# A change to a kernel

A Trainium2 kernel in raw Bass. Each change is traced through the code before it is run; then its result is given, and at the end why.

## The inputs

From the reference program:

~~~python
D_MODEL = 1024
BATCH = 1
SEQ = 1024
DEPTH = 2
DEC_BATCH = 8
DEC_SEQ = 4
PAST_LEN = 2048
PAGE_SIZE = 128
N_MIXERS = 4
GROUP_W = D_MODEL // N_MIXERS
HEAD_DIM = 64
N_HEADS = GROUP_W // HEAD_DIM
CONV_W = 3
DIL_PAIRS = ((128, 1), (512, 4), (2048, 16))
DIL_BLOCK = 128
MAX_WINDOW = 2048
DSA_TOPK = 256
DSA_QBLOCK = 128
IDX_HEADS = 4
IDX_DIM = 32
CHUNK = 128
GMLP_GROUPS = 4
ROPE_THETA = 500000.0
ROPE_FRAC = 4
D_FF = -(-8 * D_MODEL // (3 * 256)) * 256
EPS = 1e-6
SPLIT_SIZES = (GROUP_W,) * 9 + (IDX_HEADS * IDX_DIM, IDX_DIM, IDX_HEADS) + (GROUP_W,) * 2
PROJ_COLS = sum(SPLIT_SIZES)
ATTN_SCALE = HEAD_DIM ** -0.5
kernel_name = "hymba_conv_dilated_dsa_gmlp_step"
_drawn_inputs = setup_inputs
def setup_inputs(seed: int = 0) -> dict:
    key = jax.random.key(seed)
    ks = jax.random.split(key, 24)
    n_pages = PAST_LEN // PAGE_SIZE
    n_pool = (5 * DEC_BATCH * n_pages) // 4
    wb = min(MAX_WINDOW, PAST_LEN)
    def nrm(k, shape, s=1.0):
        return s * jax.random.normal(k, shape, jnp.float32)
    perm = jax.random.permutation(ks[8], n_pool)
    page_table = perm[:DEC_BATCH * n_pages].reshape(DEC_BATCH, n_pages).astype(jnp.int32)
    return {
        "x_prompt": nrm(ks[0], (BATCH, SEQ, D_MODEL)),
        "x_sample": nrm(ks[1], (DEC_BATCH, DEC_SEQ, D_MODEL)),
        "cache_conv_a": nrm(ks[2], (DEPTH, DEC_BATCH, CONV_W - 1, GROUP_W)),
        "cache_k_b": nrm(ks[3], (DEPTH, DEC_BATCH, wb, N_HEADS, HEAD_DIM)),
        "cache_v_b": nrm(ks[4], (DEPTH, DEC_BATCH, wb, N_HEADS, HEAD_DIM)),
        "cache_k_c": nrm(ks[5], (DEPTH, n_pool, PAGE_SIZE, N_HEADS, HEAD_DIM)),
        "cache_v_c": nrm(ks[6], (DEPTH, n_pool, PAGE_SIZE, N_HEADS, HEAD_DIM)),
        "cache_kidx_c": nrm(ks[7], (DEPTH, n_pool, PAGE_SIZE, IDX_DIM)),
        "page_table": page_table,
        "w_in": nrm(ks[9], (DEPTH, D_MODEL, PROJ_COLS), D_MODEL ** -0.5),
        "conv_w_a": nrm(ks[10], (DEPTH, CONV_W, GROUP_W), 0.5),
        "ln_g_d": 1.0 + nrm(ks[11], (DEPTH, GROUP_W), 0.05),
        "ln_b_d": nrm(ks[12], (DEPTH, GROUP_W), 0.02),
        "w_s_d": nrm(ks[13], (DEPTH, GMLP_GROUPS, CHUNK, CHUNK), CHUNK ** -0.5),
        "b_s_d": 1.0 + nrm(ks[14], (DEPTH, GMLP_GROUPS, CHUNK), 0.1),
        "w_o": nrm(ks[15], (DEPTH, D_MODEL, D_MODEL), D_MODEL ** -0.5),
        "w_gate": nrm(ks[16], (DEPTH, D_MODEL, D_FF), D_MODEL ** -0.5),
        "w_up": nrm(ks[17], (DEPTH, D_MODEL, D_FF), D_MODEL ** -0.5),
        "w_down": nrm(ks[18], (DEPTH, D_FF, D_MODEL), D_FF ** -0.5),
        "g_pre_mix": 1.0 + nrm(ks[19], (DEPTH, D_MODEL), 0.05),
        "g_post_mix": 1.0 + nrm(ks[20], (DEPTH, D_MODEL), 0.05),
        "g_pre_ffn": 1.0 + nrm(ks[21], (DEPTH, D_MODEL), 0.05),
        "g_post_ffn": 1.0 + nrm(ks[22], (DEPTH, D_MODEL), 0.05),
    }
def setup_inputs(seed=0):
    import zlib
    import numpy as np
    out = dict(_drawn_inputs(seed))
    spreads = {}
    factors = {'ln_b_d': 2.872}
    for name, (base, spread) in spreads.items():
        noise = np.random.default_rng([zlib.crc32(name.encode()), seed]).standard_normal(out[name].shape)
        drawn = base * np.exp(spread * noise) if base else spread * noise
        out[name] = __import__('jax').numpy.asarray(drawn.astype(out[name].dtype))
    for name, factor in factors.items():
        out[name] = (out[name] * factor).astype(out[name].dtype)
    return out
~~~

## The kernel

This version passes the check below. Parts that the changes do not touch are left out, as marked.

~~~python
from contextlib import ExitStack, contextmanager
import numpy as np
import concourse.bass as bass
from concourse import mybir
ALU = mybir.AluOpType
ACT = mybir.ActivationFunctionType
AX = mybir.AxisListType
F32 = mybir.dt.float32
BF16 = mybir.dt.bfloat16
I32 = mybir.dt.int32
F32R = mybir.dt.float32r
P = 128
D = 1024
DEPTH = 2
SEQ = 1024
DB, DT = 8, 4
# ... lines 17 to 24 left out
FF = 2816
# ... lines 26 to 29 left out
SLOTS = [7, 6, 3, 2, "s", 5, 4]
N_COUNTED = 4
MASKED = ["s", 7, 6, 5, 4, 3, 2]
KC = D // P
FC = FF // P
NS = DB * DT
TILES = SEQ // P + 1
PT = SEQ // P
T = SEQ + NS
TH = T // 3
# ... lines 40 to 61 left out
def tok(n):
    return P if n < PT else NS
def cols(n):
    return slice(n * P, n * P + tok(n))
# ... lines 66 to 127 left out
        c.nc, c.io, c.tag = nc, io, ""
# ... lines 129 to 162 left out
        c.ps = es.enter_context(nc.psum_tensor("ps", [P, NBANK, 512], F32))
        c.xpark = nc.dram_tensor("xpark", (P, KC * T), F32, kind="Internal").ap()
        c.apark = nc.dram_tensor("apark", (P, FC * T), F32, kind="Internal").ap()
        c.ident = sb("ident", [P, P])
        c.ones = sb("ones", [P, P])
        c.eps = sb("eps", [P, 1])
# ... lines 169 to 172 left out
        c.xT = sb("xT", [P, KC, T])
        c.act_at = nc.sbuf_base
        c.act_hi = sb("act_hi", [P, KC, T], F32R)
        c.hT = nc.alloc_sbuf_tensor_at("hT", [P, KC, T], F32, offset=c.act_at)
        c.m_at = nc.sbuf_base
# ... lines 178 to 193 left out
def load_x(c, st):
    nc, io, ps, xT, hT = c.nc, c.io, c.ps, c.xT, c.hT
# ... lines 196 to 211 left out
    with nc.Block() as block:
# ... lines 213 to 303 left out
        def _(dve):
# ... lines 305 to 320 left out
            for q in range(4):
                rows = slice(32 * q, 32 * q + 32)
# ... lines 323 to 347 left out
def early_buffers(c, sem):
    at = [PAGES_AT]
    def place(name, shape):
        t = c.nc.alloc_sbuf_tensor_at(name, shape, F32, offset=at[0])
        at[0] += 4 * int(np.prod(shape[1:]))
        return t
# ... lines 354 to 364 left out
    c.gains = c.nc.alloc_sbuf_tensor_at("gains", [P, 4, KC], F32, offset=GAINS_AT)
# ... lines 366 to 378 left out
    for dst, name in ((c.causal[:, :], "causal"), (c.rep_heads[:, :], "rep_heads"), (c.sum_heads[:, :], "sum_heads"), (c.new_ok[:, :], "new_ok"),
                      (c.bounds[:, :, :].rearrange("p q r -> p (q r)"), "count_bounds")):
# ... lines 381 to 401 left out
def mix_in(c, st):
    nc, io, ps, hT, l = c.nc, c.io, c.ps, c.hT, c.l
# ... lines 404 to 407 left out
    NSTAGE = 4
# ... lines 409 to 447 left out
    rows = {x: NS if x == "s" else P for x in SLOTS}
# ... lines 449 to 478 left out
    NU = len(units)
# ... lines 480 to 487 left out
    NCONST, NLATE = 16 * 6, 16 * 12
    CHUNK_AT = T0 + T1
    SAMPLE_AT = CHUNK_AT + len(chunks)
    SPREAD_AT = SAMPLE_AT + HC + 3
# ... lines 492 to 511 left out
    bank = [i % 2 if i < SPREAD_AT else (0, 1, 5, 6, 7)[(i - SPREAD_AT) % 5] for i in range(NU)]
    turn_bank = [2 if i + TURN_LAG < SPREAD_AT or r % 2 else 4 for r, i in enumerate(roping)]
    turned_before = [max((x for x in range(r) if turn_bank[x] == turn_bank[r]), default=None) for r in range(NTP)]
    before = [max((j for j in range(i) if bank[j] == bank[i]), default=None) for i in range(NU)]
# ... lines 516 to 521 left out
        return sum(units[roping[x]][0] in (IX, CK, BK) for x in range(r) if x % NSTAGE == e)
# ... lines 523 to 528 left out
    with nc.Block() as block:
# ... lines 530 to 580 left out
        def _(pe):
# ... lines 582 to 682 left out
            def gate(x):
# ... lines 684 to 689 left out
                for k in range(2):
                    if tiles[0] < PT:
                        out, bias = ps[:, 3, k * 2 * P:(k + 1) * 2 * P], b_pair[:, k, :, :].rearrange("p n t -> p (n t)")
                    else:
                        out = ps[:, 3, k * 2 * P:k * 2 * P + NS].rearrange("p (b t) -> p b t", b=DB)
                        bias = b_pair[:, k, 0, 0:DT].unsqueeze(1).to_broadcast([2, DB, DT])
# ... lines 696 to 745 left out
        def _(act):
            def unload(i):
                g, n, th = units[i]
                act.wait_ge(proj_done, i + 1)
                if g in ROWS:
# ... lines 751 to 755 left out
                    if i in rope_at:
# ... lines 757 to 762 left out
                        dst = stage[:m, r % NSTAGE, 0:w]
                    else:
                        w = GW
                        dst = c.vn[:m, n, :] if g == DV else c.v["c" if g == CV else "b"][:m, n, :]
# ... lines 767 to 802 left out
            def unturn(r):
# ... lines 804 to 806 left out
                dst = c.mT[:, c.chunk[x]:c.chunk[x] + 2, cols(n)] if g in (CQ, BQ) else c.kT[x][:, :, cols(n)]
# ... lines 808 to 1197 left out
def attend(c, st):
    nc, io, ps, l = c.nc, c.io, c.ps, c.l
# ... lines 1200 to 1214 left out
    S = sb("scores", [P, 2, 2, SEQ])
# ... lines 1216 to 1228 left out
    O_BANK, K_BANK, S_BANK = 4, 5, 7
# ... lines 1230 to 1234 left out
    QB = 4
# ... lines 1236 to 1243 left out
    NSLOT = len(slots)
# ... lines 1245 to 1247 left out
    items = [("k", *it) for it in kitems] + [("v", *it) for it in kitems]
    NQ = NK // QB
# ... lines 1250 to 1258 left out
    def loads_of(i):
        _, x, ci, a, nt, b = items[i]
        dst = slots[i % NSLOT].rearrange("p (t n) -> p t n", t=4)
        src = win[items[i][0]][b]
# ... lines 1263 to 1267 left out
        before = [j for j in range(i % NSLOT, i + 1, NSLOT)]
# ... lines 1269 to 1294 left out
    halves = [(Q, hf, j) for Q in range(NQ) for hf in range(2) for j in range(0, QB, 2)]
# ... lines 1296 to 1315 left out
    for _, todo in waiting:
# ... lines 1317 to 1357 left out
    with nc.Block() as block:
# ... lines 1359 to 1384 left out
        def _(pe):
# ... lines 1386 to 1429 left out
            def quad(Q, hf):
# ... lines 1431 to 1443 left out
                if u and hf and x == "c":
                    pe.wait_ge(q["rep_16"], 1)
                    pe.matmul(ps[:, S_BANK, 0:nt * P], rep_rows_16[:, :], c.mask_s[:, a * P:(a + nt) * P], start=False, stop=True,
                              skip_group_check=True).then_inc(q["qk"], 1)
# ... lines 1448 to 1456 left out
            def turn_probs(g):
# ... lines 1458 to 1465 left out
                bank = K_BANK + g % 2
# ... lines 1467 to 1534 left out
        def _(act):
# ... lines 1536 to 1549 left out
            def copy_keys(i, hf):
                Q, idx, dst, src = keys_of(i, hf)
# ... lines 1552 to 1563 left out
            def copy_probs(g):
                if g % 2:
                    return
                dst, src = probs_of(g)
# ... lines 1568 to 1593 left out
        def _(dve):
            spills = [0]
            def bias_scores(i):
                j, a, w = pieces[i]
                x, n, p = jobs[j]
                N = (n + 1) * P
# ... lines 1600 to 1604 left out
                bias = bias_b[:, SEQ - N + a:SEQ - N + a + w] if x == "b" else c.mask_c[:, mask_at(n)][:, a:a + w]
# ... lines 1606 to 1625 left out
            def copy_keys(i, hf):
                Q, idx, dst, src = keys_of(i + 1, hf)
# ... lines 1628 to 1651 left out
            def copy_probs(g):
                if g % 2 == 0:
                    return
                dst, src = probs_of(g)
# ... lines 1656 to 1675 left out
            def place_queries(x):
# ... lines 1677 to 1680 left out
                for hp in range(2):
                    for hl in range(2):
                        h = 2 * hp + hl
                        rows = slice(64 * hl, 64 * hl + 64)
# ... lines 1685 to 1729 left out
def channel(c, st):
    nc, io, ps, l, xT, mT, hT = c.nc, c.io, c.ps, c.l, c.xT, c.mT, c.hT
    xpark = c.xpark.rearrange("p (k t) -> p k t", k=KC)
    apark = c.apark.rearrange("p (f t) -> p f t", f=FC)
    of = lambda th: slice(th * TH, (th + 1) * TH)
    final = l == DEPTH - 1
    third = lambda a, th: a[:, :, of(th)]
    bank = lambda b: ps[:, b, 0:TH]
    def place(name, at, shape, dt=F32):
        assert at + 4 * int(np.prod(shape[1:])) <= SBUF_END
        return nc.alloc_sbuf_tensor_at(name + c.tag, shape, dt, offset=at)
# ... lines 1741 to 1748 left out
    gains = c.gains
    assert at_scr + 24 * TH <= GAINS_AT
    def y(th, k):
        return y_odd[:, k, :] if th == 1 else y_even[:, k, :] if k < 6 else y_even2[:, k - 6, :]
# ... lines 1753 to 1793 left out
    NQ = 2 * PAIRS
# ... lines 1795 to 1800 left out
    S, R, PB, V = half(0), half(2), half(4), half(6)
# ... lines 1802 to 1812 left out
    far_at = [S5_AT + 4 * FC * TH + 7168, S5_AT + 4 * FC * TH + 7168 + 4 * TH, c.m_at + 30720 + 4 * TH, c.m_at + 8 * TH,
              rest + 4 * FC * TH, rest + 4 * FC * TH + 4 * TH]
    d_hi = [place(f"a_hi{i}", S5_AT + 4 * TH * (6 + i) if i < NEAR else far_at[i - NEAR], [P, TH], F32R) for i in range(FC)]
    far_free = {18: 7 * NQ - 2, 19: 7 * NQ}
    d_lo = place("a_lo", rest, [P, FC, TH], F32R)
    GROUPS = ((0, 8), (8, 14), (14, 22))
    wd_lo_at = [over, S2_AT]
    HI0B_AT = S5_AT + 4 * FC * TH
    wd_hi_at = [(J3_LO_AT, HI0B_AT, HI0B_AT + 3072), tuple(S2_AT + 11264 + 512 * a for a, _ in GROUPS)]
    wd_raw = [place(f"wd_raw{s_}", a, [P, FC, P]) for s_, a in enumerate(wd_lo_at)]
    wd_lo = [place(f"wd_lo{s_}", a, [P, FC, P], F32R) for s_, a in enumerate(wd_lo_at)]
    wd_hi = [[place(f"wd_hi{s_}{g}", at[g], [P, b - a, P], F32R) for g, (a, b) in enumerate(GROUPS)] for s_, at in enumerate(wd_hi_at)]
    sq2, acc2 = place("down_sq", c.m_at + 4224, [P, 2, TH]), place("down_acc", c.m_at + 30720, [P, TH])
    rstd1, rstd2 = c.rstd_y, c.rstd_x
# ... lines 1827 to 1842 stand in the diff
    unit_bank = lambda n: n if n < 7 else (0, 1, 7, 2, 3)[n - 7]
    bank_user = lambda n: max((x for x in range(n) if unit_bank(x) == unit_bank(n)), default=None)
    n_of = {x: n for n, x in enumerate(seq)}
    up = lambda n: seq[n][0] % 2
    nth = [sum(up(x) == up(n) for x in range(n + 1)) for n in range(len(seq))]
    UPS = [n for n in range(len(seq)) if up(n)]
    s = lambda n: c.layer_sem(f"ch_{n}")
    x_in, x1_in, parked, w_in = ([s(f"{n}{i}") for i in range(m)] for n, m in (("x_in", 3), ("x1_in", 3), ("parked", 3), ("w_in", NPRE)))
# ... lines 1851 to 1857 stand in the diff
    w_hi_done, w_lo_done, mm, sg_done, mul = (s(n) for n in ("w_hi", "w_lo", "mm", "silu", "mul"))
    first_out = [s(f"first_out{i}") for i in range(3)]
# ... lines 1860 to 1865 left out
    d_hi_done, d_lo_done, f_used, w_used = (s(n) for n in ("a_hi", "a_lo", "f_used", "wd_used"))
    wd_in = [[s(f"wd_in{s_}{g}") for g in range(3)] for s_ in range(2)]
    wd_hi_done, wd_lo_pool, wd_lo_dve = (s(n) for n in ("wd_hi", "wd_lo_pool", "wd_lo_dve"))
# ... lines 1869 to 1876 stand in the diff
    wd_by_pool = [x for x in wd_his if x[1] < 2]
    wd_pool_nth = {x: i + 1 for i, x in enumerate(wd_by_pool)}
    def wait_f_used(eng, th, i):
        u = KC * th + KC - 1
        if i + 1 in (b for _, b in GROUPS):
            eng.wait_ge(w_used, 3 * u + group_of[i] + 1)
        else:
            eng.wait_ge(f_used, th * (FC - 3) + i + 1 - group_of[i])
    with nc.Block() as block:
        @block.sync
        def _(sp):
# ... lines 1888 to 1895 left out
            def first_park(u):
                j, th = seq[UPS[u]]
                sp.wait_ge(mul, u + 1)
                sp.dma_start(apark[:, j // 2, of(th)], a_raw[:, u % 3, :]).then_inc(first_out[u % 3], 16)
# ... lines 1900 to 1913 left out
            def load_down(u, g):
# ... lines 1915 to 1917 left out
                dst, src, done = wd_raw[u % 2], wd[:, :, (u % KC) * P:(u % KC + 1) * P], wd_in[u % 2][g]
# ... lines 1919 to 1946 left out
            sp.wait_ge(m_root, 6)
# ... lines 1948 to 1968 left out
            for x in range(NX + 4, FC - 2):
# ... lines 1970 to 1974 left out
            load_a(FC - 2)
            load_a(FC - 1)
            load_down(1, 1)
            load_down(1, 2)
# ... lines 1979 to 1990 stand in the diff
                if d == KC - 1:
                    for x in ahead[NX:NX + 4]:
                        load_a(x)
                if u + 2 < NU:
# ... lines 1995 to 1998 left out
                if u + 2 < NU:
# ... lines 2000 to 2004 left out
                if u == x1_at[0]:
# ... lines 2006 to 2008 left out
                for n in range(3):
                    if x1_at[n] <= u < x1_at[n] + 4:
# ... lines 2011 to 2018 stand in the diff
                    n = u // KC - 1
                    sp.wait_ge(x2_done, KC * (n + 1))
                    sp.dma_start(third(xpark, n), third(xT, n)).then_inc(c.x_parked, 16)
            if final:
# ... lines 2023 to 2029 stand in the diff
            load_index_constants(c, sp)
            sp.wait_ge(x1_in[2], 64)
        @block.tensor
        def _(pe):
            def terms(b, hi, lo, x_hi, x_lo, first, end):
                for i, (w, x) in enumerate(((hi, x_lo), (hi, x_hi), (lo, x_hi))):
                    ins = pe.matmul(bank(b), w, x, start=first and i == 0, stop=end and i == 2)
                return ins
            def add_up(rows, b, sem):
                pe.matmul(bank(b), c.ones[:, :], rows, start=True, stop=True).then_inc(sem, 1)
            def mix(d, k, th):
# ... lines 2041 to 2047 stand in the diff
                pe.wait_ge(m_root, 2 * th + 1)
                add_up(y(th, 0), 7, m_sum)
            for d in range(KC):
                pe.matmul(bank(d), wo_hi[:, 0, d * P:(d + 1) * P], act_hi[:, 0, of(0)], start=True, stop=False)
            pe.wait_ge(m_lo, 1)
            for d in range(KC):
                pe.matmul(bank(d), wo_hi[:, 0, d * P:(d + 1) * P], act_lo[:, 0, of(0)], start=False, stop=False)
            pe.wait_ge(wo_lo_done, 1)
            for d in range(KC):
                pe.matmul(bank(d), wo_lo[:, 0, d * P:(d + 1) * P], act_hi[:, 0, of(0)], start=False, stop=False)
            for k in range(1, KC):
                pe.wait_ge(wo_lo_done, k + 1)
                pe.wait_ge(m_lo, k + 1)
                for d in range(KC):
                    ins = mix(d, k, 0)
                    if k == KC - 1:
                        ins.then_inc(m_mm, 1)
# ... lines 2065 to 2071 stand in the diff
                        if d == 0:
                            pe.wait_ge(m_lo, KC * th + k + 1)
# ... lines 2074 to 2076 left out
                    ins.then_inc(m_mm, 1)
# ... lines 2078 to 2081 left out
            for n, (j, th) in enumerate(seq):
                user = bank_user(n)
# ... lines 2084 to 2090 stand in the diff
                    pe.wait_ge(mul if up(user) else sg_done, nth[user])
                if th == 0:
                    pe.wait_ge(w_lo_done, j + 1)
                for k in range(KC):
                    if j == 0:
                        pe.wait_ge(h_lo, KC * th + k + 1)
                    ins = terms(unit_bank(n), w_hi[j][:, k, :], w_lo[j][:, k, :], act_hi[:, k, of(th)], act_lo[:, k, of(th)], k == 0, k == KC - 1)
# ... lines 2098 to 2132 left out
            def sum_y(th):
                pe.wait_ge(d_add, (KC - 1) * (th + 1))
                pe.wait_ge(post, 4 * NQ)
                pe.wait_ge(d_root, th)
                add_up(acc2[:, :], 6, d_sum)
            def take_y(d):
                if d == 0:
                    pe.wait_ge(d_root, 2)
                pe.wait_ge(d_sq, 2 * KC + d + 1)
                pe.matmul(bank(6), c.ones[:, :], sq2[:, d % 2, :] if d else acc2[:, :], start=d == 0, stop=d == KC - 1).then_inc(d_taken, 1)
            def take_x(th, *ks):
                for k in ks:
                    if k == 0:
                        pe.wait_ge(post, 4 * NQ)
                        pe.wait_ge(x2_root, th)
                    pe.wait_ge(x2_sq, KC * th + k + 1)
# ... lines 2149 to 2172 stand in the diff
                if u < 6:
                    pe.wait_ge(a_mul if b < 4 else post, 4 * PAIRS - 3 + b // 2 if b < 4 else 4 * NQ - 1)
                else:
                    pe.wait_ge(y_done, u - 5)
                for i in range(FC):
# ... lines 2178 to 2184 left out
                    if d == 0:
                        pe.wait_ge(d_lo_done, FC * th + i + 1)
                    ins = terms(b, wd_hi[u % 2][g][:, i - a, :], wd_lo[u % 2][:, i, :], d_hi[i][:, :], d_lo[:, i, :], i == 0, i == FC - 1)
                    if i + 1 == end:
# ... lines 2189 to 2213 stand in the diff
                act.activation(act_hi[:, k, of(th)], mT[:, k, of(th)], ACT.Copy).then_inc(m_hi, 1)
            def keep(th, d):
                act.wait_ge(m_mm, KC * th + d + 1)
                if d == 0 and th:
                    act.wait_ge(m_sum, 2 * th - 1)
                if d >= 3:
                    act.wait_ge(m_add, (KC - 1) * th + d - 2)
# ... lines 2221 to 2227 stand in the diff
                    act.wait_ge(h_raw, KC * (r // 2)) if r > 1 else None
                act.activation(rstd[:, :], bank(7), ACT.Sqrt, bias=c.eps[:, 0:1], scale=1.0 / D).then_inc(m_root, 1)
            def square_x(th, *ks):
                for k in ks:
                    act.wait_ge(x_done, KC * th + k + 1)
                    act.activation(y(th, k), xT[:, k, of(th)], ACT.Square).then_inc(x_sq, 1)
            def split_h(th, *ks):
                for k in ks:
                    act.wait_ge(h_raw, KC * th + k + 1)
                    act.activation(act_hi[:, k, of(th)], xT[:, k, of(th)], ACT.Copy).then_inc(h_hi, 1)
            def split_w(j):
                act.wait_ge(w_in[j], 16)
                act.activation(w_hi[j][:, :, :], w_raw[j][:, :, :], ACT.Copy).then_inc(w_hi_done, 1)
            for k in range(1, KC):
                act.wait_ge(wo_in[k], 16)
                act.activation(wo_hi[:, k, :], wo_raw[:, k, :], ACT.Copy).then_inc(wo_hi_done, 1)
# ... lines 2244 to 2343 left out
            def round_down(u, g):
                a, b = GROUPS[g]
                act.wait_ge(wd_in[u % 2][g], (48 if g == 0 else 32) * (u // 2 + 1))
                act.activation(wd_hi[u % 2][g][:, :, :], wd_raw[u % 2][:, a:b, :], ACT.Copy).then_inc(wd_hi_done, 1)
            def round_a(th, *fs):
                for i in fs:
                    x = FC * th + i
                    act.wait_ge(x_ring_in[x // 2 % (NX // 2)], 32 * (x // NX + 1))
                    if th:
                        wait_f_used(act, th - 1, i)
                    elif i in far_free:
# ... lines 2355 to 2368 stand in the diff
                else:
                    act.wait_ge(d_taken, KC)
                act.activation(rstd1[:, :], bank(6), ACT.Sqrt, bias=c.eps[:, 0:1], scale=1.0 / D).then_inc(d_root, 1)
            def root_x(th):
# ... lines 2373 to 2375 left out
                act.activation(rstd2[:, :], bank(7), ACT.Sqrt, bias=c.eps[:, 0:1], scale=1.0 / D).then_inc(x2_root, 1)
            def square_x2(th, *ks):
# ... lines 2378 to 2390 stand in the diff
            round_a(0, *range(8))
            round_down(0, 1)
            round_a(0, *range(8, 12))
            round_down(0, 2)
            round_a(0, *range(12, FC - 2))
            round_down(1, 0)
            round_a(0, FC - 2, FC - 1)
            for u in range(NU):
                th, d = divmod(u, KC)
# ... lines 2400 to 2406 stand in the diff
                    round_a(th + 1, *range(8))
                if u == KC + 1:
                    root_y(0)
                if u == 2 * KC + 1:
                    root_y(1)
                if not final:
# ... lines 2413 to 2415 left out
                        square_x2(u // KC - 1, 4, 5, 6, 7)
                    if u == 2 * KC:
# ... lines 2418 to 2423 stand in the diff
                    round_a(th + 1, *range(8, 16))
                if u + 2 < NU:
                    round_down(u + 2, 0)
# ... lines 2427 to 2439 stand in the diff
                for d in ds:
                    pool.wait_ge(m_sq, KC * th + d + 1)
                    if d > 1:
                        pool.wait_ge(m_add, (KC - 1) * th + d - 1)
                    pool.tensor_tensor(acc[:, :], acc[:, :], sq[:, d % 2, :], ALU.add).then_inc(m_add, 1)
            def add_x(th, *ks):
                for k in ks:
                    pool.wait_ge(x_sq, KC * th + k + 1)
                    if k > 1:
                        pool.wait_ge(x_add, (KC - 1) * th + k - 1)
                    pool.tensor_tensor(y(th, 0), y(th, 0), y(th, k), ALU.add).then_inc(x_add, 1)
# ... lines 2451 to 2453 left out
            for k in range(KC):
                if k:
                    pool.wait_ge(wo_hi_done, k)
                pool.tensor_tensor(wo_lo[:, k, :], wo_raw[:, k, :], wo_hi[:, k, :].bitcast(F32), ALU.subtract).then_inc(wo_lo_done, 1)
# ... lines 2458 to 2483 left out
            for done in range(1, NP + 1):
# ... lines 2485 to 2489 left out
                if q and pos == 1:
                    pool.wait_ge(kept, 3 * q + 2)
                    pool.wait_ge(post, 4 * (q - 1) + 1)
                    pool.tensor_tensor(w_34[:, :], s3[:, :], s4[:, :], ALU.add).then_inc(w_34_done, 1)
                if q and pos == 2:
# ... lines 2495 to 2497 left out
                    pool.tensor_tensor(t2[:, :], w_34[:, :], s1[:, :], ALU.add).then_inc(t2_done, 1)
# ... lines 2499 to 2503 left out
            def add_y2(th, d):
                pool.wait_ge(d_sq, KC * th + d + 1)
                if d > 1:
                    pool.wait_ge(d_add, (KC - 1) * th + d - 1)
                pool.tensor_tensor(acc2[:, :], acc2[:, :], sq2[:, d % 2, :], ALU.add).then_inc(d_add, 1)
# ... lines 2509 to 2512 left out
            for u in range(NU):
# ... lines 2514 to 2516 left out
                if u + 1 < NU:
                    rest_of_down(u + 1, 1)
                if u + 2 < NU:
                    rest_of_down(u + 2, 0)
                if not final and u > 2 * KC and pages < DB * PAGES // 4:
                    if pages == 0:
                        pool.wait_ge(d_lo_done, 3 * FC)
                    for _ in range(min(6, DB * PAGES // 4 - pages)):
# ... lines 2525 to 2535 stand in the diff
                for k in range(KC):
                    if th or k:
                        dve.wait_ge(m_hi, KC * th + k)
                    dve.tensor_tensor(act_lo[:, k, of(th)], mT[:, k, of(th)], act_hi[:, k, of(th)].bitcast(F32), ALU.subtract).then_inc(m_lo, 1)
            def invert(r):
                dve.wait_ge(m_root, r)
                dve.reciprocal(rstd[:, :], rstd[:, :]).then_inc(m_inv, 1)
                dve.wait_ge(m_inv, r)
            def sum_comb(n):
                x, z, op = combs[n]
                dve.wait_ge(h_raw, (2 if n == "s5" else 3) * KC)
                dve.tensor_tensor(comb_raw[n][:, :, :] if n in s_at else comb_raw[n], x, z, op).then_inc(comb_sum, 1)
            dve.wait_ge(g_in, 64)
            for th in range(3):
                invert(2 * th + 1)
                dve.wait_ge(x_in[th], 16)
                for k in range(KC + 1):
                    if k < KC:
                        dve.scalar_tensor_tensor(out=y(th, k), in0=y(th, k), scalar=gains[:, 0, k:k + 1], in1=rstd[:, :],
                                                 op0=ALU.mult, op1=ALU.mult).then_inc(scaled, 1)
                    if k:
                        dve.wait_ge(scaled, KC * th + k)
                        dve.tensor_tensor(xT[:, k - 1, of(th)], xT[:, k - 1, of(th)], y(th, k - 1), ALU.add).then_inc(x_done, 1)
                if th == 2:
                    dve.wait_ge(x_add, 3 * (KC - 1))
# ... lines 2561 to 2662 left out
            dve.tensor_tensor(w_34[:, :], s3[:, :], s4[:, :], ALU.add).then_inc(w_34_done, 1)
            dve.wait_ge(kept, 3)
            dve.wait_ge(w_34_done, 1)
            dve.tensor_tensor(t2[:, :], w_34[:, :], s1[:, :], ALU.add).then_inc(t2_done, 1)
# ... lines 2667 to 2677 left out
            rest_of_a(0, 11)
            rest_of_down(0)
# ... lines 2680 to 2687 stand in the diff
                dve.wait_ge(d_inv, th + 1)
                dve.wait_ge(x1_in[th], 64)
            def invert_2(th):
                dve.wait_ge(x2_root, th + 1)
                dve.reciprocal(rstd2[:, :], rstd2[:, :]).then_inc(x2_inv, 1)
                dve.wait_ge(x2_inv, th + 1)
            def new_x(th, *ks):
# ... lines 2695 to 2702 stand in the diff
                for k in ks:
                    dve.scalar_tensor_tensor(out=hT[:, k, of(th)], in0=xT[:, k, of(th)], scalar=gains[:, 3, k:k + 1], in1=rstd2[:, :],
                                             op0=ALU.mult, op1=ALU.mult).then_inc(h_done, 1)
            for u in range(NU):
# ... lines 2707 to 2711 left out
                if u in (KC + 1, 2 * KC + 1):
                    invert_1(u // KC - 1)
                    new_x(u // KC - 1, 0, 1, 2, 3)
                if u in (KC + 2, 2 * KC + 2):
                    new_x(u // KC - 1, 4, 5, 6, 7)
                if not final:
# ... lines 2718 to 2725 left out
                if u + 1 < NU:
                    rest_of_down(u + 1)
                if d == KC - 1 and th < 2:
# ... lines 2729 to 2742 stand in the diff
_OUTS = [("y_prompt", (1, SEQ, D)), ("y_sample", (DB, DT, D)), ("p_conv_a", (DEPTH, 1, 2, GW)),
         ("p_k_b", (DEPTH, 1, SEQ, NH, HD)), ("p_v_b", (DEPTH, 1, SEQ, NH, HD)),
         ("p_k_c", (DEPTH, 1, SEQ, NH, HD)), ("p_v_c", (DEPTH, 1, SEQ, NH, HD)), ("p_kidx_c", (DEPTH, 1, SEQ, IXD)),
# ... lines 2746 to 2748 left out
def build(nc, shapes):
    io = {n: nc.dram_tensor(f"in_{n}", sh, dt, kind="ExternalInput").ap() for n, (sh, dt) in shapes.items()}
    for n, sh in _OUTS:
        io[n] = nc.dram_tensor(f"out_{n}", sh, F32, kind="ExternalOutput").ap()
# ... lines 2753 to 2762 left out
~~~

## The check

Each version is built for the chip and then run in the instruction-level simulator with its race detector on. The run must end, and the outputs must be finite and agree with the reference within bounds. A version can fail by a data race, a semaphore race, a deadlock, NaN or inf, wrong values, a read of memory that it has not written, or a refusal by the build. The simulator fills memory that was never written with NaN and refuses most reads of bytes that still belong to an earlier tile.

## Change 1, to the kernel above

~~~diff
--- before.py
+++ after.py
@@ -1827,16 +1827,30 @@
     NU = 3 * KC
     group_of = [next(g for g, (a, b) in enumerate(GROUPS) if a <= i < b) for i in range(FC)]
     assert HI0B_AT + 7168 <= GAINS_AT and rest + 4 * FC * TH <= over and at_scr + 640 + 4096 <= GAINS_AT
-    NYT, EARLY_Y = 8, 10
+    NYT, EARLY_Y = 8, 12
     yt = place("y_tok", PAGES_AT, [P, NYT, 512])
     assert 2048 * NYT <= 16 * T
-    y_halves = [(n, half_) for n in range(5) for half_ in range(2)] + [(n, half_) for half_ in range(2) for n in range(5, TILES)]
+    y_spans = [(n * P, n * P + P) for n in range(5)] + [(5 * P, 2 * TH)]
+    late_spans = [(2 * TH + P * t, min(2 * TH + P * t + P, T)) for t in range(3)]
+    NLATE = len(late_spans)
+    y_halves = [(span, half_) for span in y_spans for half_ in range(2)] + [(span, half_) for half_ in range(2) for span in late_spans]
     NYH = len(y_halves)
-    y_ready = [KC * ((n * P + tok(n) - 1) // TH) + 4 * half_ + 4 for n, half_ in y_halves]
-    y_bank = lambda i: 7 if i < EARLY_Y else (0, 1, 2, 3, 4, 5, 7, 6)[i - EARLY_Y]
-    y_by_dve = [i >= EARLY_Y + 4 and i % 2 == 0 for i in range(NYH)]
-    y_nth = [sum(y_by_dve[x] == y_by_dve[i] for x in range(i + 1)) for i in range(NYH)]
-    early_turns = {2 * KC + 1 + i: (2 * i, 2 * i + 1) for i in range(EARLY_Y // 2)}
+    x1_tok = [place(f"x1_tok{j}", c.act_at + 4 * T * j, [P, 512]) for j in range(2 * NLATE)]
+    rstd_tok = place("rstd_tok", c.m_at + 16 * TH + 4 * TH, [P, 4])
+    late_bank = (0, 1, 2, 3, 4, 7)
+    turns = {17: ("y", 0, 1, 2), 18: ("y", 3, "x", 0, 1), 19: ("y", 4, 5, 6), 20: ("y", 7, 8, 9), 21: ("y", 10, 11, "x", 2), 22: ("x", 3, 4, 5)}
+    early_turns = {}
+    for u_, plan in turns.items():
+        kinds, kind = [], None
+        for x in plan:
+            if isinstance(x, str):
+                kind = x
+            else:
+                kinds.append((kind, x))
+        early_turns[u_] = kinds
+    bank_7 = [x for u_ in sorted(early_turns) for x in early_turns[u_]]
+    bank_7_nth = {x: i for i, x in enumerate(bank_7)}
+    TURN_AT = (5, 12, 18)
     NPRE = 4
     seq = [(j, th) for ths in ((0, 1), (2,)) for j in range(NPRE) for th in ths]
     sources = [w[:, :, f * P:(f + 1) * P] for f in range(2) for w in (wg, wu)]
@@ -1851,7 +1865,7 @@
     wo_in = c.wo_in
     c.phase_sems.extend(wo_in)
     g_in = s("g_in")
-    wo_hi_done, wo_lo_done, m_hi, m_lo, m_mm, m_sq, y_kept, m_add, m_sum, m_root, m_inv, scaled, x_done, x_sq, x_add, h_raw, h_hi, h_lo = (
+    wo_hi_done, wo_lo_done, m_hi, m_lo, m_mm, m_sq, mix_kept, m_add, m_sum, m_root, m_inv, scaled, x_done, x_sq, x_add, h_raw, h_hi, h_lo = (
         s(n) for n in ("wo_hi", "wo_lo", "m_hi", "m_lo", "m_mm", "m_sq", "y_kept", "m_add", "m_sum", "m_root", "m_inv", "scaled", "x_done",
                        "x_sq", "x_add", "h_raw", "h_hi", "h_lo"))
     c.release_left()
@@ -1869,8 +1883,8 @@
     y_done, d_sq, d_add, d_taken, d_sum, d_root, d_inv, scaled2, x2_done, x2_sq, x2_sum, x2_root, x2_inv, h_done = (
         s(n) for n in ("y_done", "d_sq", "d_add", "d_taken", "d_sum", "d_root", "d_inv", "scaled2", "x2_done", "x2_sq", "x2_sum", "x2_root",
                        "x2_inv", "h_done"))
-    y_turned, y_kept_act, y_kept_dve = s("y_turned"), s("y_kept_act"), s("y_kept_dve")
-    last_x = s("last_x")
+    y_turned, y_kept, y_late_turned, y_late, rstd_tok_root, rstd_tok_done = (
+        s(n) for n in ("y_turned", "y_tile_kept", "y_late_turned", "y_late", "rstd_tok_root", "rstd_tok"))
     y_out = [s(f"y_out{i}") for i in range(NYT)]
     wd_his = [(0, 0), (0, 1), (0, 2), (1, 0)] + [x for u in range(NU) for x in ((u + 1, 1), (u + 1, 2), (u + 2, 0)) if x[0] < NU]
     wd_hi_nth = {x: i + 1 for i, x in enumerate(wd_his)}
@@ -1979,12 +1993,17 @@
             for which in range(4):
                 sp.wait_ge(a_out[which], 16 * PAIRS)
             def store_y(i):
-                (n, half_), m = y_halves[i], tok(y_halves[i][0])
+                (a, b), half_ = y_halves[i]
                 w = slice(512 * half_, 512 * half_ + 512)
-                sp.wait_ge(y_kept_dve if y_by_dve[i] else y_kept_act, y_nth[i])
-                dst = io["y_prompt"][0, n * P:n * P + m, w] if n < PT else io["y_sample"].rearrange("b t d -> (b t) d")[:, w]
-                sp.dma_start(dst, yt[:m, i % NYT, :]).then_inc(y_out[i % NYT], 16)
-            x1_at = (3, 9, 17)
+                if i < EARLY_Y:
+                    sp.wait_ge(y_kept, bank_7_nth["y", i] + 1)
+                else:
+                    sp.wait_ge(y_late, i - EARLY_Y + 1)
+                mid = min(b, SEQ)
+                sp.dma_start(io["y_prompt"][0, a:mid, w], yt[:mid - a, i % NYT, :]).then_inc(y_out[i % NYT], 16)
+                if b > SEQ:
+                    sp.dma_start(io["y_sample"].rearrange("b t d -> (b t) d")[:, w], yt[mid - a:b - a, i % NYT, :]).then_inc(y_out[i % NYT], 16)
+            x1_at = (3, 9, 13 if final else 17)
             for u in range(NU):
                 th, d = divmod(u, KC)
                 ahead = [FC * (th + 1) + i for i in range(FC)] if th < 2 else []
@@ -2011,8 +2030,9 @@
                         k = slice(2 * (u - x1_at[n]), 2 * (u - x1_at[n]) + 2)
                         sp.dma_start(hT[:, k, of(n)], xpark[:, k, of(n)]).then_inc(x1_in[n], 16)
                 if final and u in early_turns:
-                    for i in early_turns[u]:
-                        store_y(i)
+                    for kind, i in early_turns[u]:
+                        if kind == "y":
+                            store_y(i)
                 if not final and u == 20:
                     load_columns(c, sp, 0, l + 1)
                 if not final and u in (11, 19):
@@ -2023,7 +2043,7 @@
                 for i in range(EARLY_Y, NYH):
                     store_y(i)
                 for i in range(NYT):
-                    sp.wait_ge(y_out[i], 16 * len(range(i, NYH, NYT)))
+                    sp.wait_ge(y_out[i], 16 * sum(1 + (y_halves[x][0][1] > SEQ) for x in range(i, NYH, NYT)))
                 return
             sp.wait_ge(w_used, 3 * NU)
             load_columns(c, sp, 1, l + 1)
@@ -2041,7 +2061,7 @@
                 return terms(d, wo_hi[:, k, d * P:(d + 1) * P], wo_lo[:, k, d * P:(d + 1) * P], act_hi[:, k, of(th)], act_lo[:, k, of(th)], k == 0, k == KC - 1)
             def mix_sum_1(th):
                 pe.wait_ge(m_add, (KC - 1) * (th + 1))
-                pe.wait_ge(y_kept, KC * (th + 1))
+                pe.wait_ge(mix_kept, KC * (th + 1))
                 add_up(acc[:, :], 7, m_sum)
             def mix_sum_2(th):
                 pe.wait_ge(x_add, (KC - 1) * (th + 1))
@@ -2065,7 +2085,7 @@
             for th in (1, 2):
                 for d in range(KC):
                     pe.wait_ge(m_sq, KC * (th - 1) + d + 1)
-                    pe.wait_ge(y_kept, KC * (th - 1) + d + 1)
+                    pe.wait_ge(mix_kept, KC * (th - 1) + d + 1)
                     if d == 7:
                         pe.wait_ge(m_root, 2 * th)
                     for k in range(KC):
@@ -2084,7 +2104,7 @@
                 if user is None:
                     d = unit_bank(n)
                     pe.wait_ge(m_sq, 2 * KC + d + 1)
-                    pe.wait_ge(y_kept, 2 * KC + d + 1)
+                    pe.wait_ge(mix_kept, 2 * KC + d + 1)
                     if d == 7:
                         pe.wait_ge(m_root, 6)
                 else:
@@ -2149,24 +2169,39 @@
                     ins = pe.matmul(bank(7), c.ones[:, :], hT[:, k, of(th)], start=k == 0, stop=k == KC - 1)
                     if k == KC - 1:
                         ins.then_inc(x2_sum, 1)
-            def turn_y(*halves):
-                for i in halves:
-                    n, half_ = y_halves[i]
-                    m = tok(n)
-                    if y_ready[i] <= 2 * KC:
-                        pe.wait_ge(x2_done, y_ready[i])
-                    else:
-                        pe.wait_ge(x2_done, 2 * KC + (y_ready[i] - 2 * KC) // 2)
-                        pe.wait_ge(last_x, (y_ready[i] - 2 * KC) // 2)
-                    if i >= EARLY_Y:
-                        pe.wait_ge(y_done, NU)
-                    if y_bank(i) == 7 and i:
-                        pe.wait_ge(y_kept_act, min(i, EARLY_Y))
-                    if y_bank(i) == 6:
-                        pe.wait_ge(d_root, 3)
-                    for q in range(4):
-                        ins = pe.transpose(ps[:m, y_bank(i), q * P:(q + 1) * P], xT[:, 4 * half_ + q, cols(n)], c.ident[:, :])
-                    ins.then_inc(y_turned, 1)
+            def take_tok(d):
+                if d == 0:
+                    pe.wait_ge(d_root, 2)
+                pe.wait_ge(d_sq, 2 * KC + d + 1)
+                for t, (a, b) in enumerate(late_spans):
+                    rows = (sq2[:, d % 2, :] if d else acc2)[:, a - 2 * TH:b - 2 * TH]
+                    ins = pe.matmul(ps[:b - a, 6, t:t + 1], rows, c.ones[:, 0:1], start=d == 0, stop=d == KC - 1, skip_group_check=True)
+                ins.then_inc(d_taken, 1)
+            def turn_early(kind, i):
+                nth_7 = bank_7_nth[kind, i]
+                if nth_7:
+                    pe.wait_ge(y_kept, nth_7)
+                (a, b), half_ = y_halves[i if kind == "y" else EARLY_Y + i]
+                if kind == "y":
+                    pe.wait_ge(x2_done, KC * ((b - 1) // TH) + 4 * half_ + 4)
+                else:
+                    pe.wait_ge(x1_in[2], 64)
+                for q in range(4):
+                    src = (xT if kind == "y" else hT)[:, 4 * half_ + q, a:b]
+                    ins = pe.transpose(ps[:b - a, 7, q * P:(q + 1) * P], src, c.ident[:, :])
+                ins.then_inc(y_turned, 1)
+            def turn_late(j, qs):
+                (a, b), half_ = y_halves[EARLY_Y + j]
+                for q in qs:
+                    pe.wait_ge(y_done, 2 * KC + 4 * half_ + q + 1)
+                    if q == 0:
+                        if late_bank[j] == 7:
+                            pe.wait_ge(y_kept, len(bank_7))
+                        else:
+                            pe.wait_ge(y_done, NU - 5 + late_bank[j])
+                    ins = pe.transpose(ps[:b - a, late_bank[j], q * P:(q + 1) * P], xT[:, 4 * half_ + q, a:b], c.ident[:, :])
+                    if q == 3:
+                        ins.then_inc(y_late_turned, 1)
             for u in range(NU):
                 th, d = divmod(u, KC)
                 b = u % 6
@@ -2189,25 +2224,28 @@
                         ins.then_inc(w_used, 1)
                     elif d == KC - 1:
                         ins.then_inc(f_used, 1)
-                    if final and u in early_turns and i == FC // 2:
-                        turn_y(early_turns[u][0])
+                    if final and u in early_turns and i in TURN_AT:
+                        turn_early(*early_turns[u][TURN_AT.index(i)])
+                    if final and u == NU - 2 and i in TURN_AT:
+                        turn_late(TURN_AT.index(i), range(4))
+                    if final and u == NU - 1 and i in TURN_AT:
+                        turn_late(NLATE + TURN_AT.index(i), range(3))
                 if (th, d) == (1, 0):
                     sum_y(0)
                 if (th, d) == (2, 0):
                     sum_y(1)
                 if th == 2 and d >= 2:
-                    take_y(d - 2)
+                    take_tok(d - 2) if final else take_y(d - 2)
                 if final:
-                    if u in early_turns:
-                        turn_y(early_turns[u][1])
                     continue
                 for x, at in ((0, KC + 4), (1, 2 * KC + 3)):
                     if at <= u < at + 3:
                         take_x(x, *((0, 1), (2, 3, 4), (5, 6, 7))[u - at])
             for d in range(KC - 2, KC):
-                take_y(d)
+                take_tok(d) if final else take_y(d)
             if final:
-                turn_y(*range(EARLY_Y, NYH))
+                for j in range(NLATE, 2 * NLATE):
+                    turn_late(j, (3,))
         @block.scalar
         def _(act):
             def split_m(th, k):
@@ -2221,7 +2259,7 @@
                 act.activation(sq[:, d % 2, :] if d else acc[:, :], bank(d), ACT.Square).then_inc(m_sq, 1)
                 if (th, d) == (0, 0):
                     act.wait_ge(m_lo, 3 * KC)
-                act.activation(y(th, d), bank(d), ACT.Copy).then_inc(y_kept, 1)
+                act.activation(y(th, d), bank(d), ACT.Copy).then_inc(mix_kept, 1)
             def root(r):
                 act.wait_ge(m_sum, r)
                 if r % 2:
@@ -2355,14 +2393,18 @@
                         act.wait_ge(p_mm, far_free[i])
                     act.activation(d_hi[i][:, :], x_ring[:, x % NX, :], ACT.Copy).then_inc(d_hi_done, 1)
             def square_y(th, d):
-                act.wait_ge(y_done, KC * th + d + 1)
+                if final and th == 2:
+                    act.wait_ge(w_used, 3 * (KC * th + d + 1))
+                else:
+                    act.wait_ge(y_done, KC * th + d + 1)
                 if d == 0 and th:
                     act.wait_ge(d_sum, th)
                 if th == 2 and d >= 3:
                     act.wait_ge(d_taken, d - 1)
                 elif d >= 3:
                     act.wait_ge(d_add, (KC - 1) * th + d - 2)
-                act.activation(sq2[:, d % 2, :] if d else acc2[:, :], xT[:, d, of(th)], ACT.Square).then_inc(d_sq, 1)
+                src = bank((KC * th + d) % 6) if final and th == 2 else xT[:, d, of(th)]
+                act.activation(sq2[:, d % 2, :] if d else acc2[:, :], src, ACT.Square).then_inc(d_sq, 1)
             def root_y(th):
                 if th < 2:
                     act.wait_ge(d_sum, th + 1)
@@ -2378,13 +2420,17 @@
                 for k in ks:
                     act.wait_ge(x2_done, KC * th + k + 1)
                     act.activation(hT[:, k, of(th)], xT[:, k, of(th)], ACT.Square).then_inc(x2_sq, 1)
-            def keep_y(*halves):
-                for i in halves:
-                    m = tok(y_halves[i][0])
+            def keep_early(kind, i):
+                (a, b), _ = y_halves[i if kind == "y" else EARLY_Y + i]
+                if kind == "y":
                     if i >= NYT:
                         act.wait_ge(y_out[i % NYT], 16 * (i // NYT))
-                    act.wait_ge(y_turned, i + 1)
-                    act.activation(yt[:m, i % NYT, :], ps[:m, y_bank(i), :], ACT.Copy).then_inc(y_kept_act, 1)
+                    elif i == 0:
+                        act.wait_ge(d_lo_done, 3 * FC)
+                else:
+                    act.wait_ge(x2_done, 2 * KC)
+                act.wait_ge(y_turned, bank_7_nth[kind, i] + 1)
+                act.activation((yt[:, i % NYT, :] if kind == "y" else x1_tok[i])[:b - a, :], ps[:b - a, 7, :], ACT.Copy).then_inc(y_kept, 1)
             act.wait_ge(t_lo_done, NP)
             round_down(0, 0)
             act.wait_ge(p_mm, NP - 3)
@@ -2400,7 +2446,7 @@
                 if u:
                     square_y(*divmod(u - 1, KC))
                 if final and u - 1 in early_turns:
-                    keep_y(early_turns[u - 1][1])
+                    keep_early(*early_turns[u - 1][2])
                 if u + 1 < NU:
                     round_down(u + 1, 1)
                 if d == KC - 1 and th < 2:
@@ -2418,6 +2464,8 @@
                         root_x(0)
                     if u == 2 * KC + 6:
                         root_x(1)
+                if final and u in early_turns:
+                    keep_early(*early_turns[u][0])
                 if u + 1 < NU:
                     round_down(u + 1, 2)
                 if d == KC - 1 and th < 2:
@@ -2427,13 +2475,13 @@
                 if d == KC - 1 and th < 2:
                     round_a(th + 1, *range(16, FC))
                 if final and u in early_turns:
-                    if u == 2 * KC + 1:
-                        act.wait_ge(d_lo_done, 3 * FC)
-                    keep_y(early_turns[u][0])
+                    keep_early(*early_turns[u][1])
             square_y(2, KC - 1)
-            root_y(2)
             if final:
-                keep_y(*(i for i in range(EARLY_Y, NYH) if not y_by_dve[i]))
+                act.wait_ge(d_taken, KC)
+                act.activation(rstd_tok[:, 0:NLATE], ps[:, 6, 0:NLATE], ACT.Sqrt, bias=c.eps[:, 0:1], scale=1.0 / D).then_inc(rstd_tok_root, 1)
+            else:
+                root_y(2)
         @block.gpsimd
         def _(pool):
             def add_y(th, *ds):
@@ -2525,11 +2573,6 @@
                         gather_index_page(c, pool, pages, c.rows_next)
                         pages += 1
             assert final or pages == DB * PAGES // 4
-            if final:
-                pool.wait_ge(x1_in[2], 64)
-                for k in range(0, KC, 2):
-                    pool.wait_ge(scaled2, 2 * KC + k + 1)
-                    pool.tensor_tensor(xT[:, k, of(2)], xT[:, k, of(2)], hT[:, k, of(2)], ALU.add).then_inc(last_x, 1)
         @block.vector
         def _(dve):
             for th in range(3):
@@ -2680,8 +2723,12 @@
             rest_of_a(0, *range(12, FC))
             def finish(u):
                 th, d = divmod(u, KC)
-                dve.wait_ge(w_used, 3 * (u + 1))
-                dve.tensor_copy(xT[:, d, of(th)], bank(u % 6)).then_inc(y_done, 1)
+                if final and th == 2:
+                    dve.wait_ge(d_sq, 2 * KC + d + 1)
+                    dve.tensor_scalar(xT[:, d, of(th)], bank(u % 6), gains[:, 2, d:d + 1], None, ALU.mult).then_inc(y_done, 1)
+                else:
+                    dve.wait_ge(w_used, 3 * (u + 1))
+                    dve.tensor_copy(xT[:, d, of(th)], bank(u % 6)).then_inc(y_done, 1)
             def invert_1(th):
                 dve.wait_ge(d_root, th + 1)
                 dve.reciprocal(rstd1[:, :], rstd1[:, :]).then_inc(d_inv, 1)
@@ -2695,8 +2742,6 @@
                 for k in ks:
                     dve.scalar_tensor_tensor(out=xT[:, k, of(th)], in0=xT[:, k, of(th)], scalar=gains[:, 2, k:k + 1], in1=rstd1[:, :],
                                              op0=ALU.mult, op1=ALU.mult).then_inc(scaled2, 1)
-                    if final and th == 2 and k % 2 == 0:
-                        continue
                     dve.wait_ge(scaled2, KC * th + k + 1)
                     dve.tensor_tensor(xT[:, k, of(th)], xT[:, k, of(th)], hT[:, k, of(th)], ALU.add).then_inc(x2_done, 1)
             def next_h(th, *ks):
@@ -2729,14 +2774,16 @@
                     rest_of_a(th + 1, *range(8, FC))
             finish(NU - 1)
             if final:
-                invert_1(2)
-                new_x(2, *range(KC))
-                for i in range(NYH):
-                    if y_by_dve[i]:
-                        m = tok(y_halves[i][0])
-                        dve.wait_ge(y_out[i % NYT], 16 * (i // NYT))
-                        dve.wait_ge(y_turned, i + 1)
-                        dve.tensor_copy(yt[:m, i % NYT, :], ps[:m, y_bank(i), :]).then_inc(y_kept_dve, 1)
+                dve.wait_ge(rstd_tok_root, 1)
+                dve.reciprocal(rstd_tok[:, 0:NLATE], rstd_tok[:, 0:NLATE]).then_inc(rstd_tok_done, 1)
+                dve.wait_ge(rstd_tok_done, 1)
+                for j in range(2 * NLATE):
+                    i, t = EARLY_Y + j, j % NLATE
+                    (a, b), _ = y_halves[i]
+                    dve.wait_ge(y_out[i % NYT], 16 * (i // NYT))
+                    dve.wait_ge(y_late_turned, j + 1)
+                    dve.scalar_tensor_tensor(out=yt[:b - a, i % NYT, :], in0=ps[:b - a, late_bank[j], :], scalar=rstd_tok[:b - a, t:t + 1],
+                                             in1=x1_tok[j][:b - a, :], op0=ALU.mult, op1=ALU.add).then_inc(y_late, 1)
 _INS = ["x_prompt", "x_sample", "cache_conv_a", "cache_k_b", "cache_v_b", "cache_k_c", "cache_v_c", "cache_kidx_c", "page_table",
         "w_in", "conv_w_a", "ln_g_d", "ln_b_d", "w_s_d", "b_s_d", "w_o", "w_gate", "w_up", "w_down",
         "g_pre_mix", "g_post_mix", "g_pre_ffn", "g_post_ffn"]
~~~

### Trace

1. The diff in order.
 - Constants: `EARLY_Y` 8-slot plan 10→12, new spans, `x1_tok` at `c.act_at + 4 * T * j`, `rstd_tok` at `c.m_at + 20*TH`, `late_bank`, `turns`, `TURN_AT`.
 - Semaphores: `y_kept` renamed `mix_kept` in the mix phase; new `y_kept`, `y_late_turned`, `y_late`, `rstd_tok_root`, `rstd_tok_done`; `last_x` and the two older keep counters go.
 - SP: `store_y` by span, a second DMA for the sample rows, `x1_at[2]` 17→13 in the final layer, new tail count.
 - PE: `turn_y` replaced by `take_tok` (bank 6, columns 0..2), `turn_early` (bank 7), `turn_late` (banks 0-4, 7).
 - ACT: `square_y` reads PSUM in the last third; `keep_early`; token-wise root from bank 6.
 - Pool: the final additions go.
 - DVE: `finish` scales by the gain after the square; the tail applies `rstd_tok` and adds `x1_tok`.

2. Spans. T = 1056, TH = 352, 2*TH = 704. `y_spans` are five of 128 and (640,704), so 12 halves. `late_spans` are (704,832), (832,960), (960,1056), of 128, 128 and 96 rows; NLATE = 3, NYH = 18. `turns` holds 18 entries, y0..y11 and x0..x5, so `len(bank_7)` = 18.

3. Bank 7. Does each transpose wait for the previous reader? `pe.wait_ge(y_kept, nth_7)` waits for every earlier keep, and ACT keeps in the same order: first slot after `square_y` area, second at the loop end, third in the next trip. Trip u=18: y3 at i=5 needs y_kept 3, where y2 is kept at ACT's u=18 after `square_y(17)`. x0 at i=12 needs 4, kept mid-trip. x1 at i=18 needs 5, kept after `round_down(20, 0)`, whose buffer is freed by i=7 of u=18. PE is past that, so no cycle. SP at u=17 blocks on y2 after issuing the loads of u=19, which ACT's u=18 needs; closed.

4. Reads of the early turns. y4 (256,384): 383//352 = 1, so x2_done 12; y11 needs 16. `new_x(1, ...)` on DVE at u=17 and 18 gives 16. In the last third nothing increments `x2_done`, and no printed final-layer wait asks for more than 16. Closed by `KC * ((b - 1) // TH) + 4 * half_ + 4`.

5. `x1_tok[j]` takes bytes 0..2047 of hT row j; row thirds are 0..1407, 1408..2815, 2816..4223. Does it hit hT's last third, still being transposed? No, 2048 < 2816. The first two thirds are last read by `new_x(0)` and `new_x(1)`; `act.wait_ge(x2_done, 2 * KC)` covers both. The earlier load at u=13 writes only the last third; the first third is already loaded into the same rows at u=3. Lines that might use those bytes are left out.

6. Units of the last third. ACT squares bank u%6 after `w_used` 3(u+1); DVE waits for `d_sq` 2*KC+d+1 before reading the same bank, so the two never meet there. PE reuses a bank after `y_done` u-5, which follows both. d=0: ACT waits d_sum 2, given by `sum_y(1)` after u=16. d=7: needs d_taken 6, given by `take_tok(5)` at the end of u=23. No cycle.

7. `turn_late`. j=0 at u=22 uses bank 0 and waits y_done 19, unit 18, the last user of bank 0. j=3 waits 22 for bank 3 (unit 21), j=4 waits 23 for bank 4 (unit 22), j=5 waits y_kept 18 for bank 7. At u=23, q=2 waits y_done 23; unit 22's square needs d_taken 5, from `take_tok(4)` at u=22. Closed. q=3 comes after the loop with y_done 24.

8. Slots of `yt`. i=12 goes to slot 4 and waits 16 (y4); i=16 goes to slot 0 and waits 32 (y0, y8). Double stores happen only for i=14 and i=17, the last users of slots 6 and 1, so no middle wait miscounts; the tail sum counts two for them.

9. `x1_tok` read on DVE: the tail starts with `dve.wait_ge(rstd_tok_root, 1)`, incremented by ACT after its keeps, and ScalarE is strict FIFO by the Trainium skill's PSUM page. Closed. `rstd_tok` starts at m_at+7040, exactly where `sq2` ends (4224 + 2816); other tenants there are not printed. Partitions 96..127 of column 2 hold earlier `sum_y(1)` sums in bank 6, so reading them is not a first read, and they are not used.

10. Now `take_tok`'s accumulation. Per d it issues three matmuls to `ps[:b - a, 6, t:t + 1]` with `start=d == 0, stop=d == KC - 1, skip_group_check=True`. Do three open groups in one bank survive three starts? The Trainium skill's PSUM page says a start clears the written-bits, not the data, over the whole 2 KiB bank on every 32-partition quadrant it writes; a later matmul without start overwrites where the bit is clear.
 - d=0, t=0: clears bank 6 on all four quadrants, writes column 0, sets its bit.
 - d=0, t=1: 128 rows, clears all four quadrants again, column 0's bit included; sets column 1.
 - d=0, t=2: 96 rows, clears quadrants 0-2, so column 1's bit goes there; sets column 2.
 - d=1, t=0: start is False, bit clear, so column 0 is overwritten by the d=1 sum. Column 1 is overwritten on partitions 0-95 and added on 96-127. Column 2 adds.
 - d=2..7: all bits are set, everything adds.

11. Could ordering or a seed save it? The d=0 starts run back to back in the loop over t, so the clears always follow the earlier writes; no memset seeds the bank. The flag `skip_group_check` does not change the bits. Column 0 ends with the squares of d=1..7, seven of eight feature blocks; so does column 1 for 96 of 128 tokens.

12. Effect. `Sqrt(scale=1.0 / D)` then the reciprocal give an rstd too large by about sqrt(8/7), near 1.07, for tokens 704..831 and 832..927. The tail multiplies the gained FFN output by it, so that unit-scale term is about 7% too large in `y_prompt`. Values stay finite. The other arithmetic splits operands into high and low parts to hold float32 accuracy, so a 7% error on 224 tokens should not fit any such bound.

13. Weighing. Semaphore counts, bank hand-overs and slots traced in steps 3 to 9 close, leaving only unprinted tenants as risk. The loss of the d=0 block in step 10 occurs on every schedule, with no wait or operand rule tripping first. The forecast is that the run ends with finite, wrong `y_prompt` rows.

Verdict before the run: it gives wrong values (chance of passing: 6 in 100).

### Result

The version passed the check.

## Why change 1 passed

A near version failed with a data race:

~~~text
PsumBankConflict: PSUM bank conflict (core 0): PE WRITE(ps) and the earlier DVE READ(ps) both use PSUM bank 3, partitions 0-31, and nothing orders them: the earlier instruction is DVE instruction #3216 and engine PE is only synchronized with DVE instructions through #3215.
[cut]
~~~

From that version to this one:

~~~diff
--- before.py
+++ after.py
@@ -2195,6 +2195,9 @@
                 for q in qs:
                     pe.wait_ge(y_done, 2 * KC + 4 * half_ + q + 1)
-                    if q == 0 and late_bank[j] == 7:
-                        pe.wait_ge(y_kept, len(bank_7))
+                    if q == 0:
+                        if late_bank[j] == 7:
+                            pe.wait_ge(y_kept, len(bank_7))
+                        else:
+                            pe.wait_ge(y_done, NU - 5 + late_bank[j])
                     ins = pe.transpose(ps[:b - a, late_bank[j], q * P:(q + 1) * P], xT[:, 4 * half_ + q, a:b], c.ident[:, :])
                     if q == 3:
~~~

The easiest place to break is bank reuse in `turn_late`. Its transposes write banks 0 to 4, which DVE's `finish` reads through `bank(u % 6)`. The last users of those banks are units 18 to 22.

For j=3, `half_` is 1, so the source wait at q=0 is `2 * KC + 4 * half_ + q + 1` = 21. That covers units 0 to 20, while bank 3 was last used by unit 21. The near version had only this wait there, and its message reports a PE write and DVE read #3216 on bank 3, with PE synchronized through #3215. The read is likely unit 21's `tensor_scalar`.

The added `pe.wait_ge(y_done, NU - 5 + late_bank[j])` asks for 22 on bank 3 and 23 on bank 4. It cannot deadlock: unit 22's square needs `d_taken` 5, from `take_tok(4)` at u=22. Bank 7 is held by `pe.wait_ge(y_kept, len(bank_7))`, which is 18.

The three sums in bank 6 stay open. By the Trainium skill's PSUM page, the later starts clear column 0's bits, so its d=0 term is lost. The simulator pass disagrees with that prediction of harm. Whether its clear is narrower or the bounds admit the error, no run shows; the chip is not run.

The trace in hindsight. Steps 10 to 12 carried the wrong forecast. Step 10 applied the page's bank-wide clear to `start=d == 0, stop=d == KC - 1, skip_group_check=True`. That is what the page states for trn2.

Step 12 then said a 7% error "should not fit any such bound". No bound is printed; high and low operand parts are no tolerance, and the error touches only the FFN term added to `x1_tok`. The check's wording, "agree with the reference within bounds", already showed that this link was unproved, so the forecast that step 13 drew from a loss that "occurs on every schedule" was too strong.

Step 7 did reach the risk that broke the near version, with the right counts 19, 22 and 23.

Step 9 closed the `x1_tok` read by FIFO alone. A semaphore chain is printed: `turn_late` for j=5 waits `y_kept` 18, `take_tok(7)` follows on PE, ACT waits `d_taken` 8 and only then raises `rstd_tok_root`.

To carry over. When transposes reuse PSUM banks that another engine drains, compare the wait for the source data with the count that the last user of each destination bank raises; on bank 3 they were 21 and 22. Keep a chip rule about several starts in one bank apart from a forecast of the simulator's verdict when the bounds are not printed.
